# A change to a kernel

A Trainium2 kernel in Tile. Each change is traced through the code before it is run; then its result is given, and at the end why.

## The inputs

From the reference program:

~~~python
D_MODEL = 1024
BATCH = 1
SEQ = 1024
DEPTH = 1
MEM_LEN = 256
N_MIXERS = 4
GROUP_WIDTH = D_MODEL // N_MIXERS
DIL_HEADS = 4
DIL_HEAD_DIM = GROUP_WIDTH // DIL_HEADS
DIL_BRANCHES = ((128, 1), (512, 4), (2048, 16))
ATTN_BLOCK = 128
RET_HEADS = 4
RET_DK = GROUP_WIDTH // RET_HEADS
RET_DV = GROUP_WIDTH // RET_HEADS
RET_CHUNK = 128
GLA_HEADS = 4
GLA_DV = GROUP_WIDTH // GLA_HEADS
GLA_DK = GLA_DV // 2
GLA_GATE_RANK = 16
GLA_TAU = 16.0
GLA_CHUNK = 64
S5_CH = 16
S5_GROUPS = GROUP_WIDTH // S5_CH
S5_STATE = 64
S5_DT_MIN = 1e-3
S5_DT_MAX = 1e-1
MEM_HEADS = 4
MEM_HEAD_DIM = D_MODEL // MEM_HEADS
D_FF = (8 * D_MODEL + 767) // 768 * 256
DEEPNORM_ALPHA = (2 * DEPTH) ** 0.25
DEEPNORM_BETA = (8 * DEPTH) ** -0.25
LN_EPS = 1e-5
NEG_INF = -1e30
D_IN = sum(IN_SIZES)
kernel_name = 'hybrid_dilated_ret_gla_s5_block'
_first_inputs = setup_inputs
_narrow_inputs = setup_inputs
~~~

## The kernel

This version passes the check below. Parts that the changes do not touch are left out, as marked.

~~~python
import math
from contextlib import ExitStack
import numpy as np
import concourse.bass as bass
import concourse.tile as tile
from concourse import mybir
F32 = mybir.dt.float32
F32R = mybir.dt.float32r
I32 = mybir.dt.int32
U8 = mybir.dt.uint8
AF = mybir.ActivationFunctionType
ALU = mybir.AluOpType
PSUM = bass.MemoryType.PSUM
P = 128
S = 1024
NT = S // P
D = 1024
KC = D // P
DFF = 2816
NFF = DFF // P
# ... lines 21 to 60 stand in the diff
        mm(out, l[0], r[1], start=False, stop=False)
        mm(out, l[1], r[0], start=False, stop=stop)
# ... lines 63 to 71 stand in the diff
        t = self.small(s + "t", [P, n])
        nc.vector.tensor_scalar(out=y.bitcast(I32), in0=v.bitcast(I32), scalar1=1, scalar2=None,
                                op0=ALU.logical_shift_right)
        nc.vector.tensor_scalar(out=y.bitcast(I32), in0=y.bitcast(I32), scalar1=-1.0, scalar2=1597463007.0,
                                op0=ALU.mult, op1=ALU.add)
        for _ in range(3):
            nc.vector.tensor_tensor(out=t, in0=y, in1=y, op=ALU.mult)
            nc.vector.tensor_tensor(out=t, in0=t, in1=v, op=ALU.mult)
            nc.vector.tensor_scalar(out=t, in0=t, scalar1=-0.5, scalar2=1.5, op0=ALU.mult, op1=ALU.add)
            nc.vector.tensor_tensor(out=y, in0=y, in1=t, op=ALU.mult)
# ... lines 82 to 88 stand in the diff
        st = self.small("lnst", [P, 2, 6])
        for i in range(2):
            nc.vector.bn_stats(out=st[:, i, :], in_=x[:, i * 512:(i + 1) * 512])
        mv = self.small("lnmv", [P, 2])
        nc.vector.bn_aggr(out=mv, in_=st.rearrange("p a b -> p (a b)"))
        v = self.small("lnv", [P, 1])
        nc.vector.tensor_scalar(out=v, in0=mv[:, 1:2], scalar1=EPS, scalar2=None, op0=ALU.add)
        rs = self.rsqrt(v, 1, "ln")
        nc.vector.scalar_tensor_tensor(out=x, in0=x, scalar=mv[:, 0:1], in1=g, op0=ALU.subtract, op1=ALU.mult)
        nc.vector.scalar_tensor_tensor(out=x, in0=x, scalar=rs, in1=b, op0=ALU.mult, op1=ALU.add)
    def transpose_x(self, x, dst, tt):
        nc = self.nc
        c0 = (tt % 4) * P
        for q in range(2):
            ps = self.ps.tile([P, 4, P], F32, tag="tr", name=self.nm("xt"), bufs=2)
# ... lines 104 to 106 left out
            for kp in range(2):
                o = 2 * q + kp
                src = ps[:, 2 * kp:2 * kp + 2, :]
                hi = dst[0][o].rearrange("p (k t) -> p k t", k=2)[:, :, c0:c0 + P]
                lo = dst[1][o].rearrange("p (k t) -> p k t", k=2)[:, :, c0:c0 + P]
                self.split(hi, lo, src)
    def new_xT(self, s):
        return [[self.big(s, F32R) for _ in range(4)] for _ in range(2)]
    @staticmethod
    def kT(xT, k):
        return [xT[i][k // 2][:, (k % 2) * 512:(k % 2) * 512 + 512] for i in range(2)]
    def mem_kv(self):
# ... lines 119 to 126 stand in the diff
            m[1].append(lo)
        def mem(k):
            return [m[i][k // 4][:, (k % 4) * 256:(k % 4) * 256 + 256] for i in range(2)]
        self.KT = [[self.big("KT", F32R) for _ in range(2)] for _ in range(2)]
        self.V = [[self.big("V", F32R) for _ in range(2)] for _ in range(2)]
        for f in range(8):
            w = self.loadw(self.a["w_kT"][f])
            ps = self.ps.tile([P, 256], F32, tag="ps", name=self.nm("kt"))
            for k in range(KC):
                self.mm3(ps, [x[:, k * P:(k + 1) * P] for x in w], mem(k), k == 0, k == KC - 1)
            sl = slice((f % 4) * 256, (f % 4) * 256 + 256)
            self.split(self.KT[0][f // 4][:, sl], self.KT[1][f // 4][:, sl], ps)
        for cg in range(2):
            ps = [self.ps.tile([P, 512], F32, tag="ps", name=self.nm("v")) for _ in range(2)]
            for kp in range(4):
                w = self.loadw(self.a["w_v"][cg, kp])
                for kk in range(2):
                    k = 2 * kp + kk
                    for mt in range(2):
                        self.mm3(ps[mt], [x[:, mt * P:(mt + 1) * P] for x in mem(k)],
                                 [x[:, kk * 512:(kk + 1) * 512] for x in w], k == 0, k == KC - 1)
            for mt in range(2):
                sl = slice(cg * 512, (cg + 1) * 512)
                self.split(self.V[0][mt][:, sl], self.V[1][mt][:, sl], ps[mt])
    def token_major(self, wname, lhs, tts, g, b, then=None):
        nc = self.nc
        for cgs in ((0,), (1,), (2, 3)):
            w = {cg: [self.loadw(self.a[wname][cg, i]) for i in range(2)] for cg in cgs}
            for tt in tts:
                for cg in cgs:
                    ps = self.ps.tile([P, 256], F32, tag="ps", name=self.nm("tm"))
                    for k in range(KC):
                        r = [x[:, (k % 4) * 256:(k % 4) * 256 + 256] for x in w[cg][k // 4]]
                        self.mm3(ps, lhs(k, tt), r, k == 0, k == KC - 1)
                    o = self.X[tt][:, cg * 256:(cg + 1) * 256]
                    nc.vector.scalar_tensor_tensor(out=o, in0=o, scalar=ALPHA, in1=ps, op0=ALU.mult, op1=ALU.add)
                if 3 in cgs:
                    self.layer_norm(self.X[tt], g, b)
                    if then:
                        then(tt)
    def mix(self, y):
# ... lines 168 to 174 stand in the diff
            return [x[:, (tt % 4) * P:(tt % 4 + 1) * P] for x in self.kT(y[tt // 4], k)]
        def then(tt):
            if tt == 3:
                xT[0] = self.new_xT("x1T")
                for t in range(4):
                    self.transpose_x(self.X[t], xT[0], t)
        self.token_major("w_mix", lhs, range(NT), g, b, then)
        return xT
    def mem_heads(self, xT):
        nc = self.nc
        oT = [[], []]
        for h in range(4):
# ... lines 187 to 189 left out
                ps = self.ps.tile([P, 512], F32, tag="ps", name=self.nm("q"))
# ... lines 191 to 194 left out
            for tp in range(2):
                ps = self.ps.tile([P, 2, 256], F32, tag="ps", name=self.nm("s"))
                for t in range(2):
                    c0 = (2 * tp + t) * P
# ... lines 199 to 216 left out
            pT = [self.big("pT", F32R) for _ in range(2)]
            for mt in range(2):
                ps = self.ps.tile([P, 4, P], F32, tag="tr", name=self.nm("pt"), bufs=2)
# ... lines 220 to 226 left out
                ps = self.ps.tile([P, 512], F32, tag="ps", name=self.nm("pv"))
# ... lines 228 to 235 left out
    def mem_out(self, oT, hf, g, b, then=None):
# ... lines 237 to 255 left out
    def ffn(self, xT, out):
# ... lines 257 to 259 left out
        for fs in groups:
            hT = []
            for f in fs:
                acc = {}
# ... lines 264 to 266 left out
                        ps = self.ps.tile([P, 512], F32, tag="ps", name=self.nm("gu"))
# ... lines 268 to 271 left out
                hh, hl = self.big("hTh", F32R), self.big("hTl", F32R)
                for hf in range(2):
# ... lines 274 to 276 left out
                    sl = slice(hf * 512, (hf + 1) * 512)
# ... lines 278 to 280 left out
            first, last = fs is groups[0], fs is groups[-1]
            for tt in range(NT):
                for nh in range(2):
                    ps = self.ps.tile([P, 512], F32, tag="ps", name=self.nm("dn"))
                    for i in range(len(hT)):
                        self.mm3(ps, [x[:, tt * P:(tt + 1) * P] for x in hT[i]],
                                 [x[:, nh * 512:(nh + 1) * 512] for x in wd[i]], i == 0, i == len(hT) - 1)
                    o = self.X[tt][:, nh * 512:(nh + 1) * 512]
                    if first:
# ... lines 290 to 293 left out
                if last:
                    self.layer_norm(self.X[tt], g, b)
                    nc.sync.dma_start(out[tt], self.X[tt])
# ... lines 297 to 303 stand in the diff
            sl = slice(hf * 512, (hf + 1) * 512)
            self.split(self.xh[k][:, sl], self.xl[k][:, sl], raw[:, sl])
    def xm(self, k, sl):
        return [self.xh[k][:, sl], self.xl[k][:, sl]]
    def proj_first(self, ps0):
        nc = self.nc
        self.load_x()
        acc = [[ps0.tile([P, 512], F32, tag="p0", name=self.nm("p0")) for _ in range(2)] for _ in range(4)]
        for kp in range(4):
            self.load_xk(2 * kp, nc.scalar)
            w = self.loadw(self.a["w_p0"][kp])
            self.load_xk(2 * kp + 1, nc.scalar)
            for kk in range(2):
                k = 2 * kp + kk
                for f in range(4):
# ... lines 319 to 352 stand in the diff
        w = [self.loadw(self.a[name][i][:, :min(c, KC - c * i) * n], min(c, KC - c * i) * n)
             for i in range(-(-KC // c))]
        out = [self.big(s) for _ in range(2)]
        for tt in range(NT):
            ps = self.ps.tile([P, n], F32, tag="ps", name=self.nm(s))
            for k in range(KC):
                self.mm3(ps, self.xm(k, slice(tt * P, (tt + 1) * P)),
                         [x[:, (k % c) * n:(k % c + 1) * n] for x in w[k // c]], k == 0, k == KC - 1)
            self.copy(out[tt // 4][:, (tt % 4) * 256:(tt % 4 + 1) * 256], ps[:, :256])
            if n > 256:
                self.copy(self.glow[:, tt, :], ps[:, 256:])
        return [out[tt // 4][:, (tt % 4) * 256:(tt % 4 + 1) * 256] for tt in range(NT)]
    def dilated(self, f, q, k, v):
        nc = self.nc
        Z = []
        for h in range(2):
            z = self.big("Z")
            nc.sync.dma_start(z, self.a["dil_bias"][2 * f + h])
            Z.append(z)
        pb, tb = [self.big("dp") for _ in range(2)], [self.big("dpT") for _ in range(2)]
# ... lines 373 to 387 stand in the diff
                                               scale=0.125, scalar=-3e38, op0=ALU.add, op1=ALU.max, accum_out=m)
                nc.vector.tensor_scalar(out=m, in0=m, scalar1=-1.0, scalar2=None, op0=ALU.mult)
                nc.scalar.activation(out=p[:, :n], in_=p[:, :n], func=AF.Exp, bias=m, scale=1.0,
                                     accum_out=l[:, h:h + 1])
                for b0 in range(0, i + 1, 4):
                    b1 = min(i + 1, b0 + 4)
                    t = self.ps.tile([P, 4, P], F32, tag="tr", name=self.nm("dt"), bufs=2)
# ... lines 395 to 407 stand in the diff
        return y
    def silu_gate(self, g, gn):
        nc = self.nc
        for f in range(2):
            for hf in range(2):
                x = g[f][:, hf * 512:(hf + 1) * 512]
                t = self.half("gate")
# ... lines 415 to 418 left out
    def head_norm(self, o, gate, y, tt, scale=None):
# ... lines 420 to 432 left out
        if scale is not None:
            nc.vector.tensor_tensor(out=rs, in0=rs, in1=scale[0], op=ALU.mult)
        on = self.half("hn")
        for h in range(4):
            nc.vector.tensor_scalar(out=on[:, h * 64:(h + 1) * 64], in0=o[h], scalar1=mv[:, h, 0:1],
                                    scalar2=rs[:, h:h + 1], op0=ALU.subtract, op1=ALU.mult)
        t = self.ps.tile([P, 4, P], F32, tag="tr", name=self.nm("hy"), bufs=2)
        for f in range(2):
            nc.tensor.transpose(t[:, f, :], on[:, f * P:(f + 1) * P], self.ident)
            sl = slice(tt * P, (tt + 1) * P)
            nc.vector.tensor_tensor(out=y[f][:, sl], in0=t[:, f, :], in1=gate[f][:, sl], op=ALU.mult)
# ... lines 444 to 455 stand in the diff
            t = self.ps.tile([P, 4, P], F32, tag="tr", name=self.nm("rk"), bufs=2)
            for f in range(2):
                nc.tensor.transpose(t[:, f, :], k[f][:, tt * P:(tt + 1) * P], self.ident)
            o = kdt[tt // 4][:, (tt % 4) * 256:(tt % 4 + 1) * 256]
            nc.vector.tensor_tensor(out=o.rearrange("p (h d) -> p h d", h=4),
                                    in0=t[:, :2, :].rearrange("p a (b d) -> p (a b) d", b=2),
                                    in1=kd.unsqueeze(2).to_broadcast([P, 4, 64]), op=ALU.mult)
# ... lines 463 to 470 left out
        for tt in range(NT):
            sl = slice(tt * P, (tt + 1) * P)
            s = self.ps.tile([P, 2, 512], F32, tag="pd", name=self.nm("rs"), bufs=2)
# ... lines 474 to 480 left out
            o = self.ps.tile([P, 2, 512], F32, tag="pd", name=self.nm("ro"), bufs=2)
# ... lines 482 to 491 left out
    def gla(self, q, k, v, g):
        nc = self.nc
        gate = self.silu_gate(g, self.gn_gla)
        gT = self.big("glowT")
        for i in range(2):
            t = self.ps.tile([P, 4, P], F32, tag="tr", name=self.nm("gt"), bufs=2)
            for j in range(4):
                nc.tensor.transpose(t[:16, j, :], self.glow[:, 4 * i + j, :], self.ident)
            self.copy(gT[:16, i * 512:(i + 1) * 512], t[:16].rearrange("p a b -> p (a b)"))
        wg, bg = self.gla_w, self.gla_b
        la, b = self.big("la"), self.big("lb")
        for i in range(2):
            ps = self.ps.tile([P, 512], F32, tag="ps", name=self.nm("gz"))
            sl = slice(i * 512, (i + 1) * 512)
            nc.tensor.matmul(ps, wg, gT[:16, sl], start=True, stop=True)
            z = self.half("gz")
            nc.scalar.activation(out=z, in_=ps, func=AF.Abs, bias=bg, scale=1.0)
# ... lines 509 to 524 stand in the diff
                                           op0=ALU.mult, op1=ALU.mult)
# ... lines 526 to 530 left out
        dcy = self.small("gdcy", [P, 16], bufs=1)
        nc.scalar.activation(out=dcy, in_=b3[:, :, 63], func=AF.Exp, scale=1.0 / 16)
        nc.vector.tensor_tensor(out=la.rearrange("p (c n) -> p c n", n=64), in0=bl.to_broadcast([P, 16, 64]),
                                in1=b3, op=ALU.subtract)
        nc.scalar.activation(out=la, in_=la, func=AF.Exp, scale=1.0 / 16)
        nc.vector.tensor_tensor(out=kd, in0=la, in1=k, op=ALU.mult)
        kdt = self.big("gkdt")
        for i in range(2):
            t = self.ps.tile([P, 4, P], F32, tag="tr", name=self.nm("gk"), bufs=2)
            for j in range(4):
                c = (4 * i + j) * P
                nc.tensor.transpose(t[:, j, :], kd[:, c:c + P], self.ident)
# ... lines 543 to 549 stand in the diff
            u = (c % 2) * 512 + tt * 64
# ... lines 551 to 555 left out
            nc.vector.scalar_tensor_tensor(out=R[:, c * 64 + 64:c * 64 + 128], in0=R[:, c * 64:c * 64 + 64],
                                           scalar=dcy[:, c:c + 1], in1=U[:, u:u + 64],
# ... lines 558 to 564 stand in the diff
            for h in range(4):
                r = slice(64 * (h // 2), 64 * (h // 2) + 64)
                nc.tensor.matmul(s[:, h // 2, (h % 2) * P:(h % 2 + 1) * P], ke[r, sl], qi[h % 2][r, sl],
                                 start=True, stop=True)
            w = att[:, (tt % 2) * 512:(tt % 2) * 512 + 512]
            nc.vector.copy_predicated(out=w.rearrange("p (a n) -> p a n", a=2),
                                      mask=self.gla_mask.rearrange("p (a n) -> p a n", a=2), data=s[:, :, :256])
            o = self.ps.tile([P, 2, 512], F32, tag="pd", name=self.nm("go"), bufs=2)
            oh = [o[:, h // 2, (h % 2) * 64:(h % 2) * 64 + 64] for h in range(4)]
            for h in range(4):
                r = slice(64 * (h // 2), 64 * (h // 2) + 64)
                nc.tensor.matmul(oh[h], w[:, h * P:(h + 1) * P], v[tt][:, h * 64:(h + 1) * 64],
                                 start=True, stop=False)
                for e in range(2):
                    c = 2 * tt + e
                    nc.tensor.matmul(oh[h][64 * e:64 * e + 64], qi[h % 2][r, c * 64:c * 64 + 64],
                                     R[r, c * 64:c * 64 + 64], start=False, stop=True,
                                     tile_position=(64 * (h // 2), 64 * e))
            self.head_norm(oh, gate, y, tt)
        return y
# ... lines 585 to 591 stand in the diff
        v.tensor_scalar(out=k, in0=x, scalar1=1.4426950408889634, scalar2=M, op0=ALU.mult, op1=ALU.add)
        v.tensor_scalar(out=k, in0=k, scalar1=M, scalar2=None, op0=ALU.subtract)
        v.scalar_tensor_tensor(out=r, in0=k, scalar=-0.693359375, in1=x, op0=ALU.mult, op1=ALU.add)
        v.scalar_tensor_tensor(out=r, in0=k, scalar=2.12194440e-4, in1=r, op0=ALU.mult, op1=ALU.add)
# ... lines 596 to 609 stand in the diff
        v.tensor_tensor(out=ph, in0=ph, in1=sn, op=ALU.add)
        v.tensor_scalar(out=sn, in0=ph, scalar1=M, scalar2=M, op0=ALU.add, op1=ALU.subtract)
        v.tensor_tensor(out=ph, in0=ph, in1=sn, op=ALU.subtract)
        v.scalar_tensor_tensor(out=cs, in0=ph, scalar=-1.0, in1=ph, op0=ALU.mult, op1=ALU.max)
        self.nc.scalar.activation(out=sn, in_=ph, func=AF.Sin, scale=6.283185)
        self.nc.scalar.activation(out=cs, in_=cs, func=AF.Sin, scale=-6.283185, bias=self.halfpi)
# ... lines 616 to 622 stand in the diff
        dt = self.exp_precise(dt, 8, "xa")
# ... lines 624 to 626 left out
        v.tensor_scalar(out=k, in0=k, scalar1=M, scalar2=None, op0=ALU.subtract)
        c1 = 6.28125
        c2 = float(np.float32(np.round((2 * math.pi - c1) * 2 ** 20) / 2 ** 20))
        c3 = 2 * math.pi - c1 - c2
        for c in (c1, c2, c3):
            v.scalar_tensor_tensor(out=th, in0=k, scalar=-c, in1=th, op0=ALU.mult, op1=ALU.add)
        v.tensor_scalar(out=f, in0=th, scalar1=0.15915494309189535, scalar2=None, op0=ALU.mult)
        fh, fl = t("fh", 8), t("fl", 8)
# ... lines 635 to 643 left out
        ph, sn, cs = t("ph", 8, 9), t("sn", 8, 9), t("cs", 8, 9)
        bc = lambda x: x.unsqueeze(2).to_broadcast([P, 8, 9])
# ... lines 646 to 654 left out
        v.reciprocal(out=den, in_=den)
# ... lines 656 to 674 left out
        c0 = [t("c0r", 8, 32), t("c0i", 8, 32)]
# ... lines 676 to 681 left out
        self.s5 = dict(pr=pr, pi=pi, rp=rp, fh=fh, fl=fl, bb=bb, c=[cr, ci], c0=c0)
    def s5_powers(self, src, t0, j0, neg, s):
        nc, v = self.nc, self.nc.vector
        pr, pi = [self.s5[q][:, j0:j0 + 4, t0:t0 + 8].unsqueeze(3).to_broadcast([P, 4, 8, 16]) for q in ("pr", "pi")]
        xr, xi = [src[i][:, j0:j0 + 4, :].unsqueeze(2).to_broadcast([P, 4, 8, 16]) for i in range(2)]
        out = []
        for i in range(2):
# ... lines 689 to 691 left out
            v.tensor_tensor(out=a4, in0=pr, in1=(xr, xi)[i], op=ALU.mult)
# ... lines 693 to 699 stand in the diff
                if i == 0:
                    v.tensor_tensor(out=o, in0=a4[r], in1=b4[r], op=ALU.subtract)
                elif neg:
                    v.scalar_tensor_tensor(out=o, in0=a4[r], scalar=-1.0, in1=b4[r], op0=ALU.mult, op1=ALU.subtract)
                else:
                    v.tensor_tensor(out=o, in0=a4[r], in1=b4[r], op=ALU.add)
            out.append(w)
        return out
    def s5_half(self, h):
        nc, v = self.nc, self.nc.vector
        B = self.s5b
        j0 = 4 * h
        su = self.su[h]
        su3 = su.rearrange("p (s c) -> p s c", c=P)
        Dt = []
        for jj in range(4):
# ... lines 716 to 722 stand in the diff
            Dt.append(d3)
        W = self.s5_powers(self.s5["bb"], 0, j0, False, B["W"])
        Cp = self.s5_powers(self.s5["c"], 1, j0, True, B["C"])
        Vw = []
        for i in range(2):
            o = B["V"][i]
            for b in range(2):
                t = self.ps.tile([P, 4, P], F32, tag="tr", name=self.nm("sV"), bufs=2)
                for q in range(4):
                    c = (4 * b + q) * P
                    nc.tensor.transpose(t[:, q, :], W[i][:, c:c + P], self.ident)
                self.copy(o[:, b * 512:(b + 1) * 512], t.rearrange("p a b -> p (a b)"))
            Vw.append(o)
        kp = self.ps.tile([P, 4, 2, 32], F32, tag="ps", name=self.nm("sK"))
        for jj in range(4):
            for dd in range(2):
                for i in range(2):
                    c = (2 * jj + dd) * P
                    nc.tensor.matmul(kp[:, jj, dd, :], W[i][:, c:c + P], self.s5["c0"][i][:, j0 + jj, :],
# ... lines 742 to 745 left out
        ph, rot = B["t"], B["rot"]
        r3 = lambda q: q.rearrange("p (j c) -> p j c", c=P)
# ... lines 748 to 754 stand in the diff
                for dd in range(2):
# ... lines 756 to 758 left out
        z, zz = B["z"], ph
        zr, zi, ta, tb = r3(z[:, :512]), r3(z[:, 512:]), r3(zz[:, :512]), r3(zz[:, 512:])
        tt = lambda o, a, b, op: v.tensor_tensor(out=o, in0=a, in1=b, op=op)
        tt(zr, cs, vp[0], ALU.mult)
        tt(ta, sn, vp[1], ALU.mult)
# ... lines 764 to 779 left out
        lo, hi = slice(0, P - 1), slice(1, P)
# ... lines 781 to 786 left out
        X = [xr, xi]
        C4d = [q.rearrange("p (j t i) -> p j t i", j=4, t=8) for q in Cp]
        g2 = B["g"][h]
        for tq in range(2):
            yp = self.ps.tile([P, 4, P], F32, tag="ps", name=self.nm("sy"))
# ... lines 792 to 796 left out
            for t in range(4):
                for i in range(2):
                    for jj in range(4):
                        nc.tensor.matmul(yp[32 * jj:32 * jj + 32, t, :], C4d[i][:, jj, 4 * tq + t, :],
                                         X[i][:, jj, :], start=False, stop=i == 1 and t == 3, tile_position=(0, 32 * jj))
            sl = slice(tq * 512, (tq + 1) * 512)
            yv, u = self.half("s5y"), self.half("s5u")
            v.scalar_tensor_tensor(out=yv, in0=su[:, sl], scalar=self.s5d[:, h:h + 1],
# ... lines 805 to 809 left out
            v.scalar_tensor_tensor(out=g2[:, sl], in0=u, scalar=1.0, in1=yv, op0=ALU.add, op1=ALU.mult)
# ... lines 811 to 817 stand in the diff
            for tq in range(2):
                sl = slice(tq * 512, (tq + 1) * 512)
                ps = self.ps.tile([P, 512], F32, tag="ps", name=self.nm("glu"))
                for k in range(2):
                    nc.tensor.matmul(ps, self.wglu[:, k, f * P:(f + 1) * P], g2[k][:, sl], start=k == 0, stop=k == 1)
                th = self.half("s5t")
                nc.scalar.activation(out=th, in_=ps, func=AF.Tanh, bias=self.bglu[:, f:f + 1], scale=0.25)
                v.scalar_tensor_tensor(out=y[f].rearrange("p (c t) -> p t c", t=8)[:, 4 * tq:4 * tq + 4, :],
                                       in0=th.rearrange("p (t c) -> p t c", c=P), scalar=1.0,
                                       in1=gq[:, sl].rearrange("p (t c) -> p t c", c=P), op0=ALU.add, op1=ALU.mult)
# ... lines 828 to 893 stand in the diff
    return np.concatenate([w[k * P:(k + 1) * P, c0:c0 + n] for k in ks], axis=1)
def tables():
# ... lines 896 to 901 left out
    f["dil_bias"] = np.stack(z)
# ... lines 903 to 905 left out
    order = [lg[h] for h in (0, 2, 1, 3)]
    hh = 2 * np.arange(2)[None, :] + np.arange(P)[:, None] // 64
# ... lines 908 to 916 left out
def host(i):
# ... lines 918 to 927 left out
    for nm, src in (("w_mix", "w_mix_out"), ("w_o", "w_mem_o")):
        w = np.asarray(i[src])[0]
        f[nm] = np.stack([np.stack([chunks_k(w, c * 256, 256, range(4 * h, 4 * h + 4)) for h in range(2)])
                          for c in range(4)])
    for nm, src in (("w_q", "w_mem_q"), ("w_gate", "w_ff_gate"), ("w_up", "w_ff_up")):
        w = np.asarray(i[src])[0]
        f[nm] = np.stack([chunks_k(w, t * P, P, range(KC)) for t in range(w.shape[1] // P)])
    f["w_down"] = np.asarray(i["w_ff_down"])[0].reshape(NFF, P, D)
    for nm in ("ln_mix", "ln_mem", "ln_ff"):
        for s in ("_g", "_b"):
            f[nm + s] = np.broadcast_to(np.asarray(i[nm + s])[0], (P, D))
    f["ident"] = np.eye(P, dtype=np.float32)
# ... lines 940 to 948 stand in the diff
    f["w_dv"] = np.stack([chunks_k(wdv, 0, 272, [min(k, KC - 1) for k in range(3 * h, 3 * h + 3)]) for h in range(3)])
    for n in ("gv", "rv"):
        f["w_" + n] = np.stack([chunks_k(w, o[n], 256, range(4 * h, 4 * h + 4)) for h in range(2)])
    f.update(tables())
    st = lambda q: q.reshape(8, 2, 64, -1).transpose(1, 2, 0, 3).reshape(P, -1)
    are, aim, ldt, br, bi, cr, ci = [np.asarray(i["s5_" + n])[0] for n in
                                     ("a_re", "a_im", "log_dt", "b_re", "b_im", "c_re", "c_im")]
    f["s5a"] = np.concatenate([st(are), st(aim), st(np.repeat(ldt[:, None], 64, axis=1))], axis=1)
    f["s5bc"] = np.concatenate([st(br), st(bi), st(cr.transpose(0, 2, 1)), st(ci.transpose(0, 2, 1))], axis=1)
# ... lines 958 to 974 left out
~~~

## The check

Each version is built for the chip and then run in the instruction-level simulator with its race detector on. The run must end, and the outputs must be finite and agree with the reference within bounds. A version can fail by a data race, a semaphore race, a deadlock, NaN or inf, wrong values, a read of memory that it has not written, or a refusal by the build. The simulator fills memory that was never written with NaN and refuses most reads of bytes that still belong to an earlier tile. Tile gives a tile its slot at its first write; tiles of one tag take their slots in the order in which the code first writes them, while other ready work may be reordered; a deadlock over slots is found when the kernel is built.

## Change 1, to the kernel above

~~~diff
--- before.py
+++ after.py
@@ -21,40 +21,50 @@
 ALPHA = 2.0 ** 0.25
 EPS = 1e-5
 WCH = 1024
-C4 = 35
+C4 = 37
 class Kernel:
     def __init__(self, ctx, tc, a):
         self.tc, self.nc, self.a, self.es = tc, tc.nc, a, ctx
         self.c4 = ctx.enter_context(tc.tile_pool(name="c4", bufs=C4))
-        self.wp = ctx.enter_context(tc.tile_pool(name="wp", bufs=4))
         self.cst = ctx.enter_context(tc.tile_pool(name="cst", bufs=1))
         self.sp = ctx.enter_context(tc.tile_pool(name="sp", bufs=4))
         self.n = 0
+        self.touch = None
         self.alt = 0
         self.ident = self.const("ident", [P, P])
     def nm(self, s):
         self.n += 1
         return f"{s}{self.n}"
-    def const(self, name, shape, dt=F32):
-        t = self.cst.tile(shape, dt, tag=name, name=self.nm(name))
+    def const(self, name, shape, dt=F32, pool=None):
+        t = (pool or self.cst).tile(shape, dt, tag=name, name=self.nm(name))
         self.nc.sync.dma_start(t, self.a[name])
         return t
     def big(self, s, dt=F32):
-        return self.c4.tile([P, 1024], dt, tag="c4", name=self.nm(s))
+        t = self.c4.tile([P, 1024], dt, tag="c4", name=self.nm(s))
+        i = self.nc.gpsimd.memset(t[:, 0:2].bitcast(F32), 0.0)
+        if self.touch is not None:
+            self.tc.add_manual_dep(i.ins, self.touch.ins.name, mybir.DependencyInfo(
+                mybir.DependencyClass.NoSync, mybir.DependencyReason.DATA), reason="allocation order")
+        self.touch = i
+        return t
     def half(self, s, dt=F32):
         return self.sp.tile([P, 512], dt, tag="t2", name=self.nm(s))
     def small(self, s, shape, dt=F32, bufs=4):
         return self.sp.tile(shape, dt, tag=s, name=self.nm(s), bufs=bufs)
     def split(self, hi, lo, src):
-        self.nc.scalar.copy(out=hi, in_=src)
+        self.last_split = self.nc.scalar.copy(out=hi, in_=src)
         self.nc.vector.tensor_tensor(out=lo, in0=src, in1=hi.bitcast(F32), op=ALU.subtract)
     def loadw(self, src, n=1024, eng=None):
-        raw = self.wp.tile([P, WCH], F32, tag="wraw", name=self.nm("wraw"), bufs=2)
+        raw = self.wp.tile([P, WCH], F32, tag="wraw", name=self.nm("wraw"), bufs=self.wb[0])
         (eng or self.nc.sync).dma_start(raw[:, :n], src)
-        hi = self.wp.tile([P, WCH], F32R, tag="whi", name=self.nm("whi"))
-        lo = self.wp.tile([P, WCH], F32R, tag="wlo", name=self.nm("wlo"))
+        hi = self.wp.tile([P, WCH], F32R, tag="whi", name=self.nm("whi"), bufs=self.wb[1])
+        lo = self.wp.tile([P, WCH], F32R, tag="wlo", name=self.nm("wlo"), bufs=self.wb[1])
         self.split(hi[:, :n], lo[:, :n], raw[:, :n])
         return hi[:, :n], lo[:, :n]
+    def gate(self, ins, anchor):
+        self.tc.add_manual_dep(ins.ins, anchor.ins.name, mybir.DependencyInfo(
+            mybir.DependencyClass.Sync, mybir.DependencyReason.DATA), reason="late")
+        return ins
     def mm3(self, out, l, r, start, stop):
         mm = self.nc.tensor.matmul
         mm(out, l[0], r[0], start=start, stop=False)
@@ -63,9 +73,8 @@
     def copy(self, out, in_):
         self.alt ^= 1
         if self.alt:
-            self.nc.scalar.copy(out=out, in_=in_)
-        else:
-            self.nc.vector.tensor_copy(out, in_)
+            return self.nc.scalar.copy(out=out, in_=in_)
+        return self.nc.vector.tensor_copy(out, in_)
     def rsqrt(self, v, n, s):
         nc = self.nc
         y = self.small(s + "y", [P, n])
@@ -82,7 +91,7 @@
         return y
     def bcast_row(self, name):
         t = self.big(name)
-        self.nc.sync.dma_start(t, self.a[name])
+        self.gate(self.nc.sync.dma_start(t, self.a[name]), self.last)
         return t
     def layer_norm(self, x, g, b):
         nc = self.nc
@@ -119,8 +128,8 @@
         nc = self.nc
         m = [[], []]
         for i in range(2):
-            raw = self.wp.tile([P, WCH], F32, tag="wraw", name=self.nm("wraw"), bufs=2)
-            nc.sync.dma_start(raw[:, :1024], self.a["memT"][i])
+            raw = self.wp.tile([P, WCH], F32, tag="wraw", name=self.nm("wraw"), bufs=self.wb[0])
+            self.gate(nc.sync.dma_start(raw[:, :1024], self.a["memT"][i]), self.last)
             hi, lo = self.big("memh", F32R), self.big("meml", F32R)
             self.split(hi, lo, raw[:, :1024])
             m[0].append(hi)
@@ -168,7 +177,7 @@
         nc = self.nc
         self.X = [self.big("X") for _ in range(NT)]
         for tt in range(NT):
-            nc.sync.dma_start(self.X[tt], self.a["x"][tt])
+            self.gate(nc.sync.dma_start(self.X[tt], self.a["x"][tt]), self.last)
         g, b = self.bcast_row("ln_mix_g"), self.bcast_row("ln_mix_b")
         xT = [None, None]
         def lhs(k, tt):
@@ -297,7 +306,7 @@
     def load_x(self):
         self.xh, self.xl = [None] * KC, [None] * KC
     def load_xk(self, k, eng):
-        raw = self.wp.tile([P, WCH], F32, tag="wraw", name=self.nm("xraw"), bufs=2)
+        raw = self.wp.tile([P, WCH], F32, tag="wraw", name=self.nm("xraw"), bufs=self.wb[0])
         eng.dma_start(raw[:, :1024], self.a["xT"][k])
         self.xh[k], self.xl[k] = self.big("xh", F32R), self.big("xl", F32R)
         for hf in range(2):
@@ -319,34 +328,68 @@
                     for hf in range(2):
                         self.mm3(acc[f][hf], [x[:, kk * 512 + f * P:kk * 512 + (f + 1) * P] for x in w],
                                  self.xm(k, slice(hf * 512, (hf + 1) * 512)), k == 0, k == KC - 1)
-        self.su, self.dq = [], []
+        self.su, g = [], []
         for f in range(2):
             t = self.big("su")
             for hf in range(2):
                 o = t.rearrange("p (s c) -> p s c", c=P)[:, :, hf * 64:(hf + 1) * 64]
-                self.copy(o, acc[f][hf].rearrange("p (c s) -> p s c", s=8))
+                self.s5_anchor = self.copy(o, acc[f][hf].rearrange("p (c s) -> p s c", s=8))
             self.su.append(t)
-        for f in range(2):
-            self.dq.append(self.split_new("dq", acc[2 + f]))
-    def split_new(self, s, acc):
-        t = [self.big(s, F32R) for _ in range(2)]
+        for f in (2, 3):
+            t = self.big("gqk")
+            for hf in range(2):
+                self.copy(t[:, hf * 512:(hf + 1) * 512], acc[f][hf])
+            g.append(t)
+        return g
+    def stack_q(self, acc):
+        nc = self.nc
+        res = []
+        for h in range(2):
+            r, o = slice(64 * h, 64 * h + 64), slice(64 - 64 * h, 128 - 64 * h)
+            t = self.big("q", F32R)
+            for hf in range(2):
+                sl, src = slice(hf * 512, (hf + 1) * 512), acc[hf][r]
+                nc.scalar.copy(out=t[r, sl], in_=src)
+                nc.vector.tensor_tensor(out=t[o, sl], in0=src, in1=t[r, sl].bitcast(F32), op=ALU.subtract)
+            res.append(t)
+        return res
+    def stack_k(self, acc):
+        nc = self.nc
+        lo = self.big("kl", F32R)
+        res = [self.big("kh", F32R) for _ in range(2)]
         for hf in range(2):
             sl = slice(hf * 512, (hf + 1) * 512)
-            self.split(t[0][:, sl], t[1][:, sl], acc[hf])
-        return t
-    def proj_fm(self, i, s, split=False):
+            for h in range(2):
+                r, o = slice(64 * h, 64 * h + 64), slice(64 - 64 * h, 128 - 64 * h)
+                src, hi = acc[hf][r], res[h]
+                nc.scalar.copy(out=hi[r, sl], in_=src)
+                nc.scalar.copy(out=hi[o, sl], in_=src)
+                nc.vector.tensor_tensor(out=lo[r, sl], in0=src, in1=hi[r, sl].bitcast(F32), op=ALU.subtract)
+        return res + [lo]
+    def fm(self, i, evac):
         w = self.loadw(self.a["w_fm"][i])
-        t = [self.big(s, F32R) for _ in range(2)] if split else self.big(s)
+        acc = []
         for hf in range(2):
-            ps = self.ps.tile([P, 512], F32, tag="ps", name=self.nm(s))
+            ps = self.ps.tile([P, 512], F32, tag="ps", name=self.nm("fm"))
             for k in range(KC):
                 self.mm3(ps, [x[:, k * P:(k + 1) * P] for x in w], self.xm(k, slice(hf * 512, (hf + 1) * 512)),
                          k == 0, k == KC - 1)
-            sl = slice(hf * 512, (hf + 1) * 512)
-            if split:
-                self.split(t[0][:, sl], t[1][:, sl], ps)
-            else:
-                self.copy(t[:, sl], ps)
+            acc.append(ps)
+            if evac:
+                evac(hf, ps)
+        return acc
+    def proj_fm(self, i, s):
+        t = self.big(s)
+        def evac(hf, ps):
+            self.last = self.copy(t[:, hf * 512:(hf + 1) * 512], ps)
+        self.fm(i, evac)
+        return t
+    def proj_su(self, i):
+        t = self.big("su")
+        def evac(hf, ps):
+            o = t.rearrange("p (s c) -> p s c", c=P)[:, :, hf * 64:(hf + 1) * 64]
+            self.last = self.copy(o, ps.rearrange("p (c s) -> p s c", s=8))
+        self.fm(i, evac)
         return t
     def proj_v(self, name, s, n):
         c = 4 if n == 256 else 3
@@ -373,15 +416,16 @@
         y = self.big("ya")
         for i in range(NT):
             n = (i + 1) * P
-            o = self.ps.tile([P, 2, 64], F32, tag="ps", name=self.nm("do"))
             l = self.small("dl", [P, 2])
+            on = self.small("don", [P, P], bufs=2)
             for h in range(2):
                 hh = 2 * f + h
-                r = slice(64 * h, 64 * h + 64)
                 s = self.ps.tile([P, 1024], F32, tag="pd", name=self.nm("ds"), bufs=2)
                 for c0 in range(0, n, 512):
                     c1 = min(n, c0 + 512)
-                    self.mm3(s[:, c0:c1], [x[r, i * P:(i + 1) * P] for x in q], [x[r, c0:c1] for x in k], True, True)
+                    r, qt = slice(64 * h, 64 * h + 64), slice(i * P, (i + 1) * P)
+                    nc.tensor.matmul(s[:, c0:c1], q[h][:, qt], k[h][:, c0:c1], start=True, stop=False)
+                    nc.tensor.matmul(s[:, c0:c1], q[h][r, qt], k[2][r, c0:c1], start=False, stop=True)
                 p, pT = pb[h], tb[h]
                 m = self.small("dm", [P, 1])
                 nc.vector.tensor_tensor_reduce(out=p[:, :n], in0=s[:, :n], in1=Z[h][:, 1024 - n:],
@@ -395,13 +439,13 @@
                     for b in range(b0, b1):
                         nc.tensor.transpose(t[:, b - b0, :], p[:, b * P:(b + 1) * P], self.ident)
                     self.copy(pT[:, b0 * P:b1 * P], t[:, :b1 - b0, :].rearrange("p a b -> p (a b)"))
+                o = self.ps.tile([P, 64], F32, tag="tr", name=self.nm("do"), bufs=2)
                 for b in range(i + 1):
-                    nc.tensor.matmul(o[:, h, :], pT[:, b * P:(b + 1) * P], v[b][:, hh * 64:(hh + 1) * 64],
+                    nc.tensor.matmul(o, pT[:, b * P:(b + 1) * P], v[b][:, hh * 64:(hh + 1) * 64],
                                      start=b == 0, stop=b == i)
-            nc.vector.reciprocal(out=l, in_=l)
-            on = self.small("don", [P, P], bufs=2)
-            nc.vector.tensor_tensor(out=on.rearrange("p (h e) -> p h e", h=2), in0=o,
-                                    in1=l.unsqueeze(2).to_broadcast([P, 2, 64]), op=ALU.mult)
+                nc.vector.reciprocal(out=l[:, h:h + 1], in_=l[:, h:h + 1])
+                nc.vector.tensor_scalar(out=on[:, h * 64:(h + 1) * 64], in0=o, scalar1=l[:, h:h + 1], scalar2=None,
+                                        op0=ALU.mult)
             t = self.ps.tile([P, 4, P], F32, tag="tr", name=self.nm("dy"), bufs=2)
             nc.tensor.transpose(t[:, 0, :], on, self.ident)
             self.copy(y[:, i * P:(i + 1) * P], t[:, 0, :])
@@ -444,12 +488,12 @@
     def retention(self, q, k, v, g):
         nc = self.nc
         dec = self.big("rdec")
-        nc.sync.dma_start(dec[:, :526], self.a["ret_dec"])
+        self.gate(nc.sync.dma_start(dec[:, :526], self.a["ret_dec"]), self.last)
         kd, g128, sc = dec[:, 512:516], dec[:, 516:518], (dec[:, 518:522], dec[:, 522:526])
         gate = self.silu_gate(g, self.gn_ret)
         U = self.ps.tile([P, 1024], F32, tag="pd", name=self.nm("rU"), bufs=2)
         R = self.big("R")
-        nc.gpsimd.memset(R[:, :128], 0.0)
+        self.gate(nc.gpsimd.memset(R[:, :128], 0.0), self.last)
         y = [self.big("yb") for _ in range(2)]
         kdt = [self.big("kdt") for _ in range(2)]
         for tt in range(NT - 1):
@@ -509,16 +553,16 @@
             nc.scalar.activation(out=z, in_=z, func=AF.Exp, scale=-1.0)
             nc.scalar.activation(out=z, in_=z, func=AF.Ln, bias=1.0, scale=1.0)
             nc.vector.tensor_scalar(out=la[:, sl], in0=ps, scalar1=bg, scalar2=0.0, op0=ALU.add, op1=ALU.min)
-            nc.vector.tensor_tensor(out=la[:, sl], in0=la[:, sl], in1=z, op=ALU.subtract)
+            anchor = nc.vector.tensor_tensor(out=la[:, sl], in0=la[:, sl], in1=z, op=ALU.subtract)
         rst = self.big("grst")
-        nc.gpsimd.memset(rst, 1.0)
+        self.gate(nc.gpsimd.memset(rst, 1.0), anchor)
         nc.gpsimd.memset(rst.rearrange("p (c n) -> p c n", n=64)[:, :, 0:1], 0.0)
         nc.vector.tensor_tensor_scan(out=b, data0=rst, data1=la, initial=0.0, op0=ALU.mult, op1=ALU.add)
         eb = rst
         qi, ke, kd = [self.big("qi") for _ in range(2)], None, la
         nc.scalar.activation(out=eb, in_=b, func=AF.Exp, scale=1.0 / 16)
         for i in range(2):
-            nc.gpsimd.memset(qi[i], 0.0)
+            self.gate(nc.gpsimd.memset(qi[i], 0.0), anchor)
         for h in range(4):
             r = slice(32 * h, 32 * h + 32)
             nc.vector.scalar_tensor_tensor(out=qi[h % 2][r], in0=q[r], scalar=32.0 ** -0.5, in1=eb[r],
@@ -543,7 +587,7 @@
             self.copy(kdt[:, i * 512:(i + 1) * 512], t.rearrange("p a b -> p (a b)"))
         U = self.ps.tile([P, 1024], F32, tag="pd", name=self.nm("gU"), bufs=2)
         R = self.big("gR")
-        nc.gpsimd.memset(R[:, :64], 0.0)
+        self.gate(nc.gpsimd.memset(R[:, :64], 0.0), anchor)
         for c in range(15):
             r = slice(64 * (c % 2), 64 * (c % 2) + 64)
             tt = c // 2
@@ -558,7 +602,7 @@
                                            op0=ALU.mult, op1=ALU.add)
         y = [self.big("yc") for _ in range(2)]
         att = self.big("gatt")
-        nc.gpsimd.memset(att, 0.0)
+        self.gate(nc.gpsimd.memset(att, 0.0), anchor)
         for tt in range(NT):
             sl = slice(tt * P, (tt + 1) * P)
             s = self.ps.tile([P, 2, 512], F32, tag="pd", name=self.nm("gs"), bufs=2)
@@ -585,7 +629,7 @@
     def exp_precise(self, x, n, s):
         nc = self.nc
         v = nc.vector
-        t = lambda q: self.small(s + q, [P, n], bufs=1)
+        t = lambda q: self.cf.tile([P, n], F32, tag=s + q, name=self.nm(s))
         k, r, p = t("k"), t("r"), t("p")
         M = 12582912.0
         v.tensor_scalar(out=x, in0=x, scalar1=-100.0, scalar2=88.72283, op0=ALU.max, op1=ALU.min)
@@ -596,14 +640,16 @@
         v.tensor_scalar(out=p, in0=r, scalar1=1.0 / 5040, scalar2=None, op0=ALU.mult)
         for c in (1.0 / 720, 1.0 / 120, 1.0 / 24, 1.0 / 6, 0.5, 1.0):
             v.scalar_tensor_tensor(out=p, in0=p, scalar=c, in1=r, op0=ALU.add, op1=ALU.mult)
-        e = self.small(s + "e", [P, n], I32, bufs=1)
+        e = self.cf.tile([P, n], I32, tag=s + "e", name=self.nm("s5e"))
         v.tensor_scalar(out=k, in0=k, scalar1=-127.0, scalar2=127.0, op0=ALU.max, op1=ALU.min)
         v.tensor_scalar(out=e, in0=k, scalar1=127.0, scalar2=8388608.0, op0=ALU.add, op1=ALU.mult)
         v.scalar_tensor_tensor(out=p, in0=p, scalar=1.0, in1=e.bitcast(F32), op0=ALU.add, op1=ALU.mult)
         return p
-    def sincos(self, ph, m, fh, fl, sn, cs):
+    def sincos(self, ph, m, fh, fl, sn, cs, anchor=None):
         v, M = self.nc.vector, 12582912.0
-        v.tensor_tensor(out=ph, in0=fh, in1=m, op=ALU.mult)
+        ins = v.tensor_tensor(out=ph, in0=fh, in1=m, op=ALU.mult)
+        if anchor is not None:
+            self.gate(ins, anchor)
         v.tensor_scalar(out=sn, in0=ph, scalar1=M, scalar2=M, op0=ALU.add, op1=ALU.subtract)
         v.tensor_tensor(out=ph, in0=ph, in1=sn, op=ALU.subtract)
         v.tensor_tensor(out=sn, in0=fl, in1=m, op=ALU.mult)
@@ -616,7 +662,7 @@
     def s5_setup(self):
         nc = self.nc
         v = nc.vector
-        t = lambda q, *sh: self.small("s5" + q, [P] + list(sh), bufs=1)
+        t = lambda q, *sh: self.cf.tile([P] + list(sh), F32, tag="s5" + q, name=self.nm("s5"))
         are, aim, dt = self.s5a[:, 0:8], self.s5a[:, 8:16], t("dt", 8)
         M = 12582912.0
         v.tensor_copy(dt, self.s5a[:, 16:24])
@@ -693,7 +739,7 @@
             v.tensor_tensor(out=b4, in0=pi, in1=(xi, xr)[i], op=ALU.mult)
             w4 = w.rearrange("p (j t i) -> p j t i", j=4, t=8)
             for g in range(2):
-                nc.gpsimd.memset(w4[64 * g:64 * g + 64, :, :, 16 - 16 * g:32 - 16 * g], 0.0)
+                self.gate(nc.gpsimd.memset(w4[64 * g:64 * g + 64, :, :, 16 - 16 * g:32 - 16 * g], 0.0), self.s5_anchor)
             for g in range(2):
                 r = slice(64 * g, 64 * g + 64)
                 o = w4[r, :, :, 16 * g:16 * g + 16]
@@ -716,7 +762,7 @@
             d = B["D"][jj]
             d3 = d.rearrange("p (s c) -> p s c", c=P)
             for dl in range(1, 4):
-                nc.gpsimd.memset(d3[32 * dl:32 * dl + 32, 0:dl, :], 0.0)
+                self.gate(nc.gpsimd.memset(d3[32 * dl:32 * dl + 32, 0:dl, :], 0.0), self.s5_anchor)
             for dl in range(4):
                 (nc.sync if dl % 2 else nc.scalar).dma_start(
                     d3[32 * dl:32 * dl + 32, dl:, :], su3[32 * jj:32 * jj + 32, 0:8 - dl, :])
@@ -748,7 +794,7 @@
         sn, cs = r3(rot[:, :512]), r3(rot[:, 512:])
         bc = lambda q: self.s5[q][:, j0:j0 + 4].unsqueeze(2).to_broadcast([P, 4, P])
         m8 = self.s5m[:, :P].unsqueeze(1).to_broadcast([P, 4, P])
-        self.sincos(r3(ph[:, :512]), m8, bc("fh"), bc("fl"), sn, cs)
+        self.sincos(r3(ph[:, :512]), m8, bc("fh"), bc("fl"), sn, cs, self.s5_anchor)
         vp = [self.ps.tile([P, 4, P], F32, tag="ps", name=self.nm("sv")) for _ in range(2)]
         for i in range(2):
             for jj in range(4):
@@ -811,7 +857,7 @@
         return g2
     def s5_glu(self, g2):
         nc, v = self.nc, self.nc.vector
-        y = [self.big("yd") for _ in range(2)]
+        y = self.s5b["V"]
         for f in range(2):
             gq = self.s5b["C"][f]
             v.tensor_scalar(out=gq, in0=g2[f], scalar1=0.25, scalar2=None, op0=ALU.mult)
@@ -828,66 +874,83 @@
         return y
     def consts(self):
         nc = self.nc
-        self.s5a = self.const("s5a", [P, 24])
-        self.s5m = self.const("s5m", [P, P + 9])
-        self.s5bc = self.const("s5bc", [P, 512])
-        self.sml = self.const("smallv", [P, 9])
+        self.s5a = self.const("s5a", [P, 24], pool=self.cf)
+        self.s5m = self.const("s5m", [P, P + 9], pool=self.cf)
+        self.s5bc = self.const("s5bc", [P, 512], pool=self.cf)
+        self.sml = self.const("smallv", [P, 9], pool=self.cf)
         s = self.sml
         self.s5d, self.gn_ret, self.gn_gla, self.gla_b = s[:, 0:2], s[:, 4:6], s[:, 6:8], s[:, 8:9]
         self.bglu = self.small("bglu", [P, 2], bufs=1)
         nc.vector.tensor_scalar(out=self.bglu, in0=s[:, 2:4], scalar1=0.5, scalar2=None, op0=ALU.mult)
-        self.wglu = self.const("w_glu", [P, 2, 256])
-        self.gla_w = self.const("gla_w", [16, P])
+        self.wglu = self.const("w_glu", [P, 2, 256], pool=self.cf)
+        self.gla_w = self.const("gla_w", [16, P], pool=self.cf)
         m = self.half("gm")
         nc.sync.dma_start(m, self.a["gla_mask"])
-        self.gla_mask = self.cst.tile([P, 512], U8, tag="gmask", name="gmask")
+        self.gla_mask = self.cf.tile([P, 512], U8, tag="gmask", name="gmask")
         nc.vector.tensor_copy(self.gla_mask, m)
         self.halfpi = self.small("halfpi", [P, 1], bufs=1)
         nc.vector.memset(self.halfpi, math.pi / 2)
-        self.glow = self.cst.tile([P, NT, 16], F32, tag="glow", name="glow")
-    def front(self):
+        self.glow = self.cf.tile([P, NT, 16], F32, tag="glow", name="glow")
+    def front(self, gq, gk):
         self.consts()
         self.s5_setup()
-        self.s5b = {n: [self.big("s5" + n) for _ in range(c)] for n, c in
-                    (("D", 4), ("W", 2), ("C", 2), ("V", 2), ("g", 2))}
+        self.s5b = {n: [self.big("s5" + n) for _ in range(c)] for n, c in (("D", 4), ("W", 2), ("C", 2))}
         for n in ("t", "rot", "z"):
             self.s5b[n] = self.big("s5" + n)
+        for n in ("V", "g"):
+            self.s5b[n] = [self.big("s5" + n) for _ in range(2)]
+        dv = self.proj_v("w_dv", "dv", 272)
         g2 = [self.s5_half(h) for h in range(2)]
-        yd = self.s5_glu(g2)
-        dv = self.proj_v("w_dv", "dv", 272)
-        ya = [self.dilated(0, self.dq[0], self.dq[1], dv)]
-        q, k = self.proj_fm(0, "dq", True), self.proj_fm(1, "dk", True)
-        ya.append(self.dilated(1, q, k, dv))
-        gq, gk = self.proj_fm(2, "gq"), self.proj_fm(3, "gk")
+        self.spill(6, self.s5_glu(g2))
+        q, k = self.stack_q(self.fm(0, None)), self.stack_k(self.fm(1, None))
+        self.spill(0, [self.dilated(0, q, k, dv)])
+        q, k = self.stack_q(self.fm(2, None)), self.stack_k(self.fm(3, None))
+        self.spill(1, [self.dilated(1, q, k, dv)])
         gv = self.proj_v("w_gv", "gv", 256)
         gog = [self.proj_fm(4 + i, "gog") for i in range(2)]
-        yc = self.gla(gq, gk, gv, gog)
+        self.spill(4, self.gla(gq, gk, gv, gog))
         rk = [self.proj_fm(8 + i, "rk") for i in range(2)]
         rv = self.proj_v("w_rv", "rv", 256)
         rq = [self.proj_fm(6 + i, "rq") for i in range(2)]
         rg = [self.proj_fm(10 + i, "rg") for i in range(2)]
-        yb = self.retention(rq, rk, rv, rg)
-        return ya + yb + yc + yd
-    def split_y(self, y):
+        return self.retention(rq, rk, rv, rg)
+    def spill(self, k, y):
+        for i, t in enumerate(y):
+            self.nc.sync.dma_start(self.ydr[k + i], t)
+    def split_y(self, yb):
         out = [self.new_xT("yT"), self.new_xT("yT")]
-        for hf in range(2):
-            for k in (0, 1, 4, 5, 6, 7, 2, 3):
+        for k in (0, 1, 4, 5, 6, 7, 2, 3):
+            if k in (2, 3):
+                raw = yb[k - 2]
+            else:
+                raw = self.wp.tile([P, WCH], F32, tag="wraw", name=self.nm("yraw"), bufs=self.wb[0])
+                self.nc.sync.dma_start(raw, self.ydr[k])
+            for hf in range(2):
                 h, l = self.kT(out[hf], k)
-                self.split(h, l, y[k][:, hf * 512:(hf + 1) * 512])
+                self.split(h, l, raw[:, hf * 512:(hf + 1) * 512])
         return out
-    def pool(self, ctx, **tags):
-        return ctx.enter_context(self.tc.tile_pool(name=self.nm("ps"), bufs=tags["bufs"], space=PSUM))
+    def psum(self, ctx, bufs):
+        return ctx.enter_context(self.tc.tile_pool(name=self.nm("ps"), bufs=bufs, space=PSUM))
+    def sbuf(self, ctx, bufs):
+        return ctx.enter_context(self.tc.tile_pool(name=self.nm("sb"), bufs=bufs))
     def run(self, out, only_front=False):
+        pool = self.es.enter_context(self.tc.tile_pool(name="ydr", bufs=1, space=bass.MemoryType.DRAM))
+        self.ydr = [pool.tile([P, 1024], F32, tag=f"ydr{k}", name=f"ydr{k}") for k in range(8)]
         with ExitStack() as c:
-            self.proj_first(self.pool(c, bufs=8))
+            self.wp, self.wb = self.sbuf(c, 1), (2, 3)
+            self.cf = self.sbuf(c, 1)
+            with ExitStack() as c1:
+                first = self.proj_first(self.psum(c1, 8))
+            with ExitStack() as c1:
+                self.ps = self.psum(c1, 2)
+                y = self.front(*first)
+                if only_front:
+                    self.spill(2, y)
+                    return self.ydr
+                self.mem_kv()
         with ExitStack() as c:
-            self.ps = self.pool(c, bufs=2)
-            y = self.front()
-            if only_front:
-                return y
-            self.mem_kv()
-        with ExitStack() as c:
-            self.ps = self.pool(c, bufs=6)
+            self.wp, self.wb = self.sbuf(c, 1), (3, 4)
+            self.ps = self.psum(c, 6)
             x2T = self.memory(self.mix(self.split_y(y)))
             self.ffn(x2T, out)
 def chunks_k(w, c0, n, ks):
@@ -940,9 +1003,10 @@
     w = np.asarray(i["w_in"])[0]
     o = dict(dq=0, dk=256, dv=512, rq=768, rk=1024, rv=1280, rg=1536, gq=1792, gk=1920, gv=2048, glow=2304,
              gog=2320, su=2576)
-    w0 = np.concatenate([w[:, o["su"]:o["su"] + 256], w[:, o["dq"]:o["dq"] + P], w[:, o["dk"]:o["dk"] + P]], axis=1)
+    o["su0"], o["su1"] = o["su"], o["su"] + P
+    w0 = np.concatenate([w[:, o[n]:o[n] + P] for n in ("su0", "su1", "gq", "gk")], axis=1)
     f["w_p0"] = np.stack([chunks_k(w0, 0, 512, (2 * p, 2 * p + 1)) for p in range(4)])
-    cols = [o["dq"] + P, o["dk"] + P] + [o[n] + t * P for n, c in (("gq", 1), ("gk", 1), ("gog", 2), ("rq", 2),
+    cols = [o["dq"], o["dk"], o["dq"] + P, o["dk"] + P] + [o[n] + t * P for n, c in (("gog", 2), ("rq", 2),
                                                                    ("rk", 2), ("rg", 2)) for t in range(c)]
     f["w_fm"] = np.stack([chunks_k(w, c, P, range(KC)) for c in cols])
     wdv = np.concatenate([w[:, o["dv"]:o["dv"] + 256], w[:, o["glow"]:o["glow"] + 16]], axis=1)
~~~

### Trace

1. Hunks in diff order.
   - C4 goes 35→37, and `wp` leaves `__init__`.
   - `const` takes a pool.
   - `big` adds a gpsimd memset of columns 0:2, chained by NoSync deps.
   - `loadw` takes its bufs from `wb`.
   - `gate` is new, and `copy` returns its instruction.
   - `bcast_row`, `mem_kv`, `mix` and `load_xk` change gating or bufs.
   - `proj_first` yields su plus gq/gk.
   - `stack_q`, `stack_k`, `fm`, `proj_fm` and `proj_su` are new or rewritten.
   - `dilated` uses stacked operands and a per-head `do` in tag "tr".
   - Retention, gla and s5 gain gates.
   - s5 smalls and constants move to `cf`.
   - `s5_glu` writes into `V`.
   - `front` is reordered, `spill`/`split_y` go through DRAM `ydr`, `run` gets new scopes, and the host column order changes.

2. Host order against indices. `cols = [dq, dk, dq+P, dk+P, gog×2, rq×2, rk×2, rg×2]`. `fm(0)`, `fm(1)` are q, k of pair 0; `fm(2)`, `fm(3)` are pair 1. `proj_fm(4+i)` is gog, 6+i rq, 8+i rk, 10+i rg. `w_p0` holds su0, su1, gq, gk at f=0..3, and `proj_first` evacuates f=0,1 to su and 2,3 to `gqk`. All match.

3. Stacked scores. For h=0, `stack_q` puts q_hi in rows 0–63 and q_lo in rows 64–127; for h=1 the halves swap. `stack_k` writes `hi[r]` and `hi[o]` from the same source, so `k[h]` holds k_hi twice. The K=128 matmul gives q_hi·k_hi + q_lo·k_hi; the second, `q[h][r]` by `k[2][r]`, gives q_hi·k_lo. `lo[r]` for h=0,1 covers all 128 rows. The sum equals the three-term product. start=True is on the first matmul only, and the second covers the same columns. Both inputs of each subtract start at the same partition; only the output of `stack_q`'s shifts, by 64. The Trainium skill's Vector page treats an output with its own start quadrant as ordinary.

   Could the two matmuls collide as different row tiles in one bank? The first occupies all 128 rows, so the K=64 one overlaps its row groups; they are not disjoint row tiles. Closed.

4. PSUM. Front pool: "ps" 2 banks, "tr" 2, "pd" 2×2, total 8. `fm(0, None)` holds both "ps" slots until `stack_q` reads them; `fm(1)` then waits for those reads only. `do` is first written after the `dt` copies of its head and freed by the `tensor_scalar`. Sequence for i=0: dt, do, dt, do, dy, two slots rotating. For i=7: dt, dt, do, dt, dt, do, dy. No tile needs a third slot to drain. The normalisation reads `l[:, h:h+1]`, written by the Exp accumulator; `on` is filled for both heads before the transpose.

5. c4 slots, now allocated at the memset in call order. Through `front`: xh/xl 16, su 2, gqk 2 = 20; D4, W2, C2 = 28; t, rot, z = 31; V2, g2 = 35; dv 2 = 37. That is exactly C4. Does any `s5_half` or `s5_glu` line ask for more? The printed ones use `half`, `B[...]` and now `V`; the former two `yd` tiles are gone. The same count on the earlier code gives 16+2+4+13 = 35 before g, so g[0] would be a 36th. Since that code passes, this hand count may be an upper bound (perhaps some left-out line releases earlier); either way 37 stays within 37.

6. Later slots. Dilated 0: x16, gqk2, dv2, q/k 5, Z/pb/tb/ya 7 = 32; the next q/k make 37, and the next Z waits for dilated 0, which depends on none of those. Gla: x16, gqk2, gv2, gog2, then about 11 more, under 37. Phase 2: KT4, V4, yb2, yT16 = 26; X8 = 34; g, b = 36. At tt=3, `x1T` needs 8, freed when yT[0]'s last matmuls (tt 3, cgs (2,3)) finish; those precede it. Later allocations stand partly in left-out lines.

7. Touch chain. Each memset depends on the previous one on the same engine, earlier in the program, so there is no cycle. A blocked memset holds the later touch memsets as well, and with them the work on their tiles. Gla's gated gpsimd memsets (`rst`, `qi`, `R`, `att`) have anchors on `la`, created earlier. For F32R tiles the memset writes through `bitcast(F32)` and every such tile is overwritten in full before matmuls: q, k, hi/lo, KT, V. A builder rule on unrounded writers is not shown by the printed lines.

8. Gates. `self.s5_anchor` is set in `proj_first`; `self.last` first in `proj_fm(4)`. Uses of `self.last` are in retention, mem_kv, mix and bcast_row, all later. Gla defines `anchor` in its i-loop before use. All anchors precede their dependents.

9. Weight pool. Phase 1 has whi/wlo of 3: `proj_v` n=272 holds exactly 3 (816 columns each), n=256 holds 2. Mem_kv uses 1 at a time. Phase 2 has 4: `token_major` with cgs (2,3) holds 4. `split_y` uses wraw tiles released per k.

10. Space. Phase 1: 37×4+8×4 = 180 KiB, equal to the former 35×4+10×4; small tiles only move to `cf`. Phase 2: 37×4096 = 151552, wp 11×4096 = 45056, ident 512, t2 8192: 205312 bytes against about 212,800, leaving about 7,500. Printed smalls: don 1024, the layer-norm set 768, head-norm and rsqrt 896; together roughly 2.6 KiB. `cf` is closed by then. It fits, with some left-out smalls.

11. Scope. `cf` tiles (glow, gla_mask, gn_ret, s5) are read only inside the first ExitStack. `bglu` and `halfpi` stay in sp.

12. DRAM and V. `spill(6, V)`, 0, 1, `spill(4, yc)` write ydr 0,1,4,5,6,7; `split_y` reads exactly those and takes 2,3 from yb. They are pool tiles, so Tile orders write and read. `s5_glu` overwrites V after both halves have read it; g2 and C stay intact, and tq 0,1 cover t 0..7.

13. Weighing. No step leads to a failure. The riskiest new access is the touch memset with exactly 37 slots at `dv`; the count of step 5 closes it. Residual risk is allocation in left-out lines and a builder check on the bitcast memset. The forecast is a pass.

Verdict before the run: it passes the check (chance of passing: 75 in 100).

### Result

The version passed the check.

## Why change 1 passed

A near version deadlocked:

~~~text
DeadlockException: Deadlock detected!
Tile ya339_2281 (needed by I-2282, InstMemset from kernel.py::44) is waiting for a slot of tag 'c4' of pool 'c4' (bufs=37); all of that tag's slots are held by Z333_2267, Z334_2270, dp335_2273, dp336_2275, dpT337_2277, dpT338_2279, dv118_579, dv119_581, gqk51_387, gqk52_391, gv307_1907, gv308_1909, kh329_2243, kh331_2255, kl330_2245, kl332_2257, qh322_2175, qh323_2181, xh14_85, xh20_101, xh23_159, xh29_175, xh32_233, xh38_249, xh41_307, xh47_323, xl15_87, xl21_103, xl24_161, xl30_177, xl33_235, xl39_251, xl42_309, xl48_325, ya204_1485, yd172_1293, yd173_1295.
[cut]
~~~

From that version to this one (the hunks that bear on the fault; 2 others are left out):

~~~diff
--- before.py
+++ after.py
@@ -342,21 +342,29 @@
             g.append(t)
         return g
-    def stack(self, s, acc):
+    def stack_q(self, acc):
         nc = self.nc
         res = []
         for h in range(2):
             r, o = slice(64 * h, 64 * h + 64), slice(64 - 64 * h, 128 - 64 * h)
-            a = self.big(s + "h", F32R)
-            b = self.big(s + "l", F32R) if s == "k" else a
+            t = self.big("q", F32R)
             for hf in range(2):
-                sl = slice(hf * 512, (hf + 1) * 512)
-                src, hi = acc[hf][r], a[r, sl].bitcast(F32)
-                nc.scalar.copy(out=a[r, sl], in_=src)
-                if s == "k":
-                    nc.scalar.copy(out=a[o, sl], in_=src)
-                    nc.vector.tensor_tensor(out=b[r, sl], in0=src, in1=hi, op=ALU.subtract)
-                nc.vector.tensor_tensor(out=b[o, sl], in0=src, in1=hi, op=ALU.subtract)
-            res.append((a, b))
+                sl, src = slice(hf * 512, (hf + 1) * 512), acc[hf][r]
+                nc.scalar.copy(out=t[r, sl], in_=src)
+                nc.vector.tensor_tensor(out=t[o, sl], in0=src, in1=t[r, sl].bitcast(F32), op=ALU.subtract)
+            res.append(t)
         return res
+    def stack_k(self, acc):
+        nc = self.nc
+        lo = self.big("kl", F32R)
+        res = [self.big("kh", F32R) for _ in range(2)]
+        for hf in range(2):
+            sl = slice(hf * 512, (hf + 1) * 512)
+            for h in range(2):
+                r, o = slice(64 * h, 64 * h + 64), slice(64 - 64 * h, 128 - 64 * h)
+                src, hi = acc[hf][r], res[h]
+                nc.scalar.copy(out=hi[r, sl], in_=src)
+                nc.scalar.copy(out=hi[o, sl], in_=src)
+                nc.vector.tensor_tensor(out=lo[r, sl], in0=src, in1=hi[r, sl].bitcast(F32), op=ALU.subtract)
+        return res + [lo]
     def fm(self, i, evac):
         w = self.loadw(self.a["w_fm"][i])
@@ -850,5 +858,5 @@
     def s5_glu(self, g2):
         nc, v = self.nc, self.nc.vector
-        y = [self.big("yd") for _ in range(2)]
+        y = self.s5b["V"]
         for f in range(2):
             gq = self.s5b["C"][f]
@@ -894,27 +902,32 @@
         dv = self.proj_v("w_dv", "dv", 272)
         g2 = [self.s5_half(h) for h in range(2)]
-        yd = self.s5_glu(g2)
-        q, k = [self.stack(n, self.fm(i, None)) for i, n in enumerate("qk")]
-        ya = [self.dilated(0, q, k, dv)]
+        self.spill(6, self.s5_glu(g2))
+        q, k = self.stack_q(self.fm(0, None)), self.stack_k(self.fm(1, None))
+        self.spill(0, [self.dilated(0, q, k, dv)])
+        q, k = self.stack_q(self.fm(2, None)), self.stack_k(self.fm(3, None))
+        self.spill(1, [self.dilated(1, q, k, dv)])
         gv = self.proj_v("w_gv", "gv", 256)
-        q, k = [self.stack(n, self.fm(2 + i, None)) for i, n in enumerate("qk")]
-        ya.append(self.dilated(1, q, k, dv))
         gog = [self.proj_fm(4 + i, "gog") for i in range(2)]
-        yc = self.gla(gq, gk, gv, gog)
+        self.spill(4, self.gla(gq, gk, gv, gog))
         rk = [self.proj_fm(8 + i, "rk") for i in range(2)]
         rv = self.proj_v("w_rv", "rv", 256)
         rq = [self.proj_fm(6 + i, "rq") for i in range(2)]
         rg = [self.proj_fm(10 + i, "rg") for i in range(2)]
-        yb = self.retention(rq, rk, rv, rg)
-        return ya + yb + yc + yd
-    def split_y(self, y):
+        return self.retention(rq, rk, rv, rg)
+    def spill(self, k, y):
+        for i, t in enumerate(y):
+            self.nc.sync.dma_start(self.ydr[k + i], t)
+    def split_y(self, yb):
         out = [self.new_xT("yT"), self.new_xT("yT")]
-        for hf in range(2):
-            for k in (0, 1, 4, 5, 6, 7, 2, 3):
+        for k in (0, 1, 4, 5, 6, 7, 2, 3):
+            if k in (2, 3):
+                raw = yb[k - 2]
+            else:
+                raw = self.wp.tile([P, WCH], F32, tag="wraw", name=self.nm("yraw"), bufs=self.wb[0])
+                self.nc.sync.dma_start(raw, self.ydr[k])
+            for hf in range(2):
                 h, l = self.kT(out[hf], k)
-                self.split(h, l, y[k][:, hf * 512:(hf + 1) * 512])
+                self.split(h, l, raw[:, hf * 512:(hf + 1) * 512])
         return out
-    def pool(self, ctx, **tags):
-        return ctx.enter_context(self.tc.tile_pool(name=self.nm("ps"), bufs=tags["bufs"], space=PSUM))
     def psum(self, ctx, bufs):
         return ctx.enter_context(self.tc.tile_pool(name=self.nm("ps"), bufs=bufs, space=PSUM))
@@ -922,4 +935,6 @@
         return ctx.enter_context(self.tc.tile_pool(name=self.nm("sb"), bufs=bufs))
     def run(self, out, only_front=False):
+        pool = self.es.enter_context(self.tc.tile_pool(name="ydr", bufs=1, space=bass.MemoryType.DRAM))
+        self.ydr = [pool.tile([P, 1024], F32, tag=f"ydr{k}", name=f"ydr{k}") for k in range(8)]
         with ExitStack() as c:
             self.wp, self.wb = self.sbuf(c, 1), (2, 3)
~~~

The near version stopped in `front` at the `c4` tag with 37 slots, where `big` claims a slot at once by its `memset`. The near version's message lists its holders when `ya339` asks for one: 16 `xh`/`xl`, 2 `gqk`, 2 `dv`, 2 `gv`, 2 `qh`, 2 `kh`, 2 `kl`, `Z`, `dp` and `dpT` with 2 each, `ya204` and 2 `yd`. That is 37. None could go: the finished `ya204` and `yd` waited for `split_y`, `x`, `gqk` and `gv` for later projections and `gla`, and the operands of the second `dilated` for the blocked instructions.

The passing version removes six of these. `self.spill(6, self.s5_glu(g2))` and `self.spill(0, ...)` send finished results to `ydr`, which releases three. `gv` is now projected after the second `dilated`, which removes two. `stack_k` keeps one `lo` tile where `stack` made one `b` per head. So that `dilated` holds 31 before its `ya` and 32 with it.

The other peak, during S5 with `dv`, is 16 + 2 + 2 + 15 + 2 = 37, which fits exactly; `y = self.s5b["V"]` adds none.

The rule is the message's: a tile waits for a slot of its tag until a holder is released.

On a chip. No chip run of this version is shown, and a pass in the simulator leaves that open.

The trace in hindsight. The forecast was right. Steps 5 and 6 decided it, by counting `c4` at S5 and at the first `dilated`. Step 6 never totals the second `dilated`, where the near version stopped; in this version that total is 32, so its conclusion stands.

Step 9 is false in "exactly 3 (816 columns each)": `min(c, KC - c * i) * n` gives 816, 816 and 544. The count of three tiles is right.

Step 12 is false in "g2 and C stay intact" as far as `C` goes: `s5_glu` itself overwrites it, since `gq = self.s5b["C"][f]` is the output of its `tensor_scalar`. This does no harm, because both calls of `s5_half` come before it and only `g2` is read as the matmul operand.

Step 5's "some left-out line releases earlier" was a guess. The later allocations of step 6, the small tiles of step 10 and the `gla` count also rest partly on left-out lines. The pass settles the doubt of step 7 about the `bitcast(F32)` memset in the builder.

To carry over. When every tile of a tag claims its slot in code order, total the held slots at each phase's last claim, including finished results still waiting for a later reader. Moving such results to DRAM, or a projection after the phase, changes that total.
